# Modulated transformer block with mLSTM, differential attention and routed experts

A Trainium2 kernel in raw Bass, and a series of changes to it. Each change is traced through the code, then its result is given.

The kernel is written as one instruction queue per engine, and explicit semaphores order the queues against each other. The sync queue streams weight chunks through a two-slot `ring`, then reloads the residual rows `x1`, the modulation rows and the expert weights. The tensor engine projects, transposes and accumulates into the eight banks of `PS`; the scalar and vector engines evacuate those banks and compute norms, gates and routing. The expert part runs a run-time number of rounds, each with `PAIRS` passes over two experts: gather, transpose, gate-up matmul, Silu product, down matmul and store. In those loops semaphore counts are compared with thresholds built from the pass index `it` or the round index `r`.

## The inputs

The reference program's inputs, by name, type and shape:

~~~text
x_prompt: float32 [1, 128, 1024]
x_sample: float32 [1, 512, 1024]
cache_k: float32 [1, 1, 128, 4, 2, 64]
cache_v: float32 [1, 1, 128, 4, 128]
state_C: float32 [1, 1, 2, 4, 128, 128]
state_n: float32 [1, 1, 2, 4, 128]
state_m: float32 [1, 1, 2, 4]
c: float32 [1, 1024]
c_ctx: float32 [1024]
w_ada: float32 [1, 1024, 6144]
b_ada: float32 [1, 6144]
norm_mix: float32 [1, 1024]
norm_ffn: float32 [1, 1024]
w_in: float32 [1, 1024, 3600]
b_gate: float32 [1, 16]
mlstm_norm: float32 [1, 512]
diff_norm: float32 [1, 512]
diff_lambda: float32 [1, 4, 64]
w_out: float32 [1, 1024, 1024]
w_route_group: float32 [1, 1024, 4]
b_route_group: float32 [1, 4]
w_route_expert: float32 [1, 1024, 16]
b_route_expert: float32 [1, 16]
w_gate_up: float32 [1, 16, 1024, 512]
w_down: float32 [1, 16, 256, 1024]
final_norm: float32 [1024]
~~~

## The kernel

This version passes the check below. Parts that the changes do not touch are left out, as marked.

~~~python
import math
from contextlib import ExitStack
import numpy as np
import concourse.bass as bass
from concourse import mybir
F32 = mybir.dt.float32
BF16 = mybir.dt.bfloat16
U32 = mybir.dt.uint32
I32 = mybir.dt.int32
ALU = mybir.AluOpType
ACT = mybir.ActivationFunctionType
AX = mybir.AxisListType
P = 128
D = 1024
KD = D // P
CTX = 128
LAT = 512
T = CTX + LAT
NT = T // P
PAST = 128
H = 4
HD = 128
QK = 64
EPS = 1e-6
GRID_W = 64
THETA = 10000.0
LAM_INIT = 0.8 - 0.6 * math.exp(0.0)
OFF = {"mq": 0, "mk": 512, "mv": 1024, "mo": 1536, "gate": 2048, "dq": 2064, "dk": 2576, "dv": 3088}
NG = 4
EG = 4
NE = NG * EG
EH = D // 4
ROUNDS = T // P
BIG = 2.0 ** 99
WIN_ORDER = ["mk", "mq", "mv", "dk", "dq", "dv", "mo"]
ALONE = 3
SMALL = 16
CHUNKS = ([("ada", n * 512) for n in range(4)] + [(w, OFF[w]) for w in WIN_ORDER]
          + [("ada", n * 512) for n in range(4, 12)] + [("out", 0), ("out", 512)])
ADA1, WIN0, ADA2, WOUT = 0, 4, 11, 19
def shape_constants():
# ... lines 42 to 48 left out
    eye4 = np.tile(np.eye(H, dtype=np.float32)[:, None, :], (1, NT, 1))
# ... lines 50 to 58 left out
    misc[:, 16:32] = np.tile(EG - np.arange(EG), NG)
# ... lines 60 to 62 left out
def build(nc, a, out, scratch):
    with ExitStack() as ctx:
        build_body(nc, ctx, a, out, scratch)
def build_body(nc, ctx, a, out, scratch):
    def sb(name, shape, dt=F32):
        return ctx.enter_context(nc.sbuf_tensor(name, shape, dt))
    def sem(name):
        return ctx.enter_context(nc.semaphore(name))
    hT = sb("hT", [P, KD * T])
    PR = sb("PR", [P, 20500])
    HM = sb("HM", [P, NT * 512])
    RING = sb("RING", [P, 2 * KD * 512])
    TMP = sb("TMP", [P, 13076])
    PS = ctx.enter_context(nc.psum_tensor("PS", [P, 8, 512], F32))
# ... lines 77 to 127 left out
    CT = TMP[:, 2048:4112].rearrange("p (d b h v) -> p d b h v", d=2, b=2, h=H)
# ... lines 129 to 176 left out
    zid = sb("zid", [P, ROUNDS * NE], U32)
    x_loaded = [sem(f"x_loaded{t}") for t in range(NT)]
    vec_loaded = sem("vec_loaded")
    small_loaded = sem("small_loaded")
    cache_loaded = sem("cache_loaded")
    bias_loaded = [sem(f"bias_loaded{b}") for b in range(2)]
    bias2_loaded = [sem(f"bias2_loaded{b}") for b in range(2)]
    row_stored = sem("row_stored")
    half_in = [sem(f"half_in{i}") for i in range(4)]
    consts_ready = sem("consts_ready")
    cols_T = sem("cols_T")
    cols_ready = sem("cols_ready")
    silc_ready = sem("silc_ready")
    rstd_ready = sem("rstd_ready")
    xn_ready = sem("xn_ready")
    xnT_done = sem("xnT_done")
    hraw_a = sem("hraw_a")
    hraw_v = sem("hraw_v")
    ada_done = sem("ada_done")
# ... lines 196 to 272 left out
    rank_done = sem("rank_done")
    slots_ready = sem("slots_ready")
    rounds_ready = sem("rounds_ready")
    zid_stored = sem("zid_stored")
    ids_stored = sem("ids_stored")
    idall_in = sem("idall_in")
    idp_ready = sem("idp_ready")
    wg_in = [sem(f"wg_in{b}") for b in range(2)]
    wd_in = [sem(f"wd_in{b}") for b in range(2)]
    xg_in = [sem(f"xg_in{b}") for b in range(2)]
    xg_T = [sem(f"xg_T{b}") for b in range(2)]
    xgT_ready = [sem(f"xgT_ready{b}") for b in range(2)]
    gu_done = [sem(f"gu_done{b}") for b in range(2)]
    sil_ready = [sem(f"sil_ready{b}") for b in range(2)]
    hid_ready = [sem(f"hid_ready{b}") for b in range(2)]
    hid_T = [sem(f"hid_T{b}") for b in range(2)]
    hidT_ready = [sem(f"hidT_ready{b}") for b in range(2)]
    dn_done = [sem(f"dn_done{b}") for b in range(2)]
    yo_ready = [sem(f"yo_ready{b}") for b in range(2)]
# ... lines 292 to 303 left out
    T_NO = {}
# ... lines 305 to 307 left out
    MG = [(0, 0), (1, 0), (0, 1), (1, 4), (0, 2), (1, 3), (0, 3), (1, 2), (0, 4), (1, 1)]
    NMG = len(MG)
    NUPD = NMG - 2
    UNITS = [(h, j) for h in range(H) for j in range(NT)]
    NU = len(UNITS)
    def ada_step(n_):
        q = 2 * (n_ - 4) + 1
        return (q // 4) * NT + 1 + q % 4
    def mix_bank(t):
        return PS[:, 7, :]
    PAIRS = NE // 2
    ADA2_N = list(range(4, 12))
    def keys(t):
        return P if t == 0 else LAT + PAST
    w_dram = {"ada": a["w_ada"][0], "out": a["w_out"][0]}
    @block.sync
    def _(sp):
        for lo, hi, src in ((0, 8, a["c_ctx"]), (8, 16, a["c"][0]), (16, 24, a["norm_mix"][0]),
                            (24, 28, a["mlstm_norm"][0]), (28, 32, a["diff_norm"][0])):
            sp.dma_start(vrows[lo:hi, :], src.rearrange("(k p) -> k p", p=P)).then_inc(vec_loaded, 16)
        sp.dma_start(vrows[32:40, :], a["state_n"][0, 0].rearrange("d h k -> (d h) k")).then_inc(vec_loaded, 16)
        sp.dma_start(ident[:], a["c_ident"]).then_inc(vec_loaded, 16)
        for t in range(NT):
            src = a["x_prompt"][0] if t == 0 else a["x_sample"][0, (t - 1) * P:t * P, :]
            sp.dma_start(x_in[:, t, :], src).then_inc(x_loaded[t], 16)
        for ci, (kind, col) in enumerate(CHUNKS):
            w = w_dram.get(kind, a["w_in"][0]).rearrange("(h k p) n -> h p k n", h=2, p=P)
            if ci >= 2:
                kind2, col2 = CHUNKS[ci - 2]
                if kind2 == "ada":
                    sp.wait_ge(ada_done, col2 // 512 + 1)
                else:
                    sp.wait_ge(mm_done, NT * (WIN_ORDER.index(kind2) + 1))
            for hf in range(2):
                sp.dma_start(ring[:, ci % 2, 4 * hf:4 * hf + 4, :],
                             w[hf, :, :, col:col + 512]).then_inc(half_in[2 * (ci % 2) + hf], 16)
        rows = scratch["mod"]
        sp.wait_ge(mix_ready, NT)
        sp.wait_ge(row_stored, 16 * 2)
        for c in range(2):
            sp.dma_start(g1b[:, c, :], rows[c, 0:D].partition_broadcast(P)).then_inc(g1_loaded, 16)
        sp.wait_ge(outs, 16 * 5)
        sp.wait_ge(row_stored, 16 * 8)
        for c in range(2):
            sp.dma_start(g2b[:, c, :], rows[c, 3 * D:4 * D].partition_broadcast(P)).then_inc(g2_loaded, 16)
        sp.wait_ge(omix, H)
        for t in range(NT):
            src = a["x_prompt"][0] if t == 0 else a["x_sample"][0, (t - 1) * P:t * P, :]
            sp.dma_start(x1[:, t, :], src).then_inc(x_loaded[t], 16)
            if t == 0:
                for s in range(2):
                    for c in range(2):
                        sp.dma_start(mod2[:, s, c, :],
                                     rows[c, D * (1 + s):D * (2 + s)].partition_broadcast(P)).then_inc(mod_loaded, 16)
        sp.dma_start(fnorm[:], a["final_norm"].partition_broadcast(P)).then_inc(fnorm_loaded, 16)
        w_gu = a["w_gate_up"][0].rearrange("e (k p) n -> p e k n", p=P)
        w_dn = a["w_down"][0].rearrange("e (k p) n -> p e k n", p=P)
        for b in range(2):
            sp.dma_start(gub[b], w_gu[:, b]).then_inc(wg_in[b], 16)
            sp.dma_start(dnb[b], w_dn[:, b]).then_inc(wd_in[b], 16)
        sp.wait_ge(rounds_ready, 1)
        n_rounds = sp.value_load(rnd[0:1, 0:1], min_val=1, max_val=ROUNDS)
        with sp.Fori(1, n_rounds * PAIRS) as it:
            first = (it % PAIRS) * 2
            for b in range(2):
                sp.wait_ge(gu_done[b], it + 1)
                sp.dma_start(gub[b], w_gu[:, bass.ds(first + b, 1)].rearrange("p e k n -> p (e k) n")
                             ).then_inc(wg_in[b], 16)
                sp.wait_ge(dn_done[b], it + 1)
                sp.dma_start(dnb[b], w_dn[:, bass.ds(first + b, 1)].rearrange("p e k n -> p (e k) n")
                             ).then_inc(wd_in[b], 16)
        for t in range(NT):
            sp.wait_ge(fin_ready, t + 1)
            dst = out["y_prompt"][0] if t == 0 else out["y_sample"][0, (t - 1) * P:t * P, :]
            sp.dma_start(dst, x1[:, t, :]).then_inc(outs, 16)
        sp.wait_ge(outs, 16 * (NT + 5))
    @block.gpsimd
    def _(pool):
        n = [0]
        def step(ins):
            n[0] += 1
            ins.then_inc(pstep, 1)
            pool.wait_ge(pstep, n[0])
        small = [(masks, a["c_masks"]), (onesf[:], a["c_masks"][:, 3]), (eye4[:], a["c_eye4"]),
# ... lines 392 to 404 left out
        for c in range(2):
            pool.dma_start(ada_b1[:, c, :], bias[c * 512:(c + 1) * 512].partition_broadcast(2)).then_inc(bias_loaded[c], 16)
        assert len(small) == SMALL
        for dst, src in small:
# ... lines 409 to 456 left out
        with pool.Fori(0, n_rounds) as r:
# ... lines 458 to 461 left out
            with pool.Fori(0, PAIRS) as q:
                it = r * PAIRS + q
                for b in range(2):
                    pool.wait_ge(xg_T[b], it + 1)
                nc.gpsimd.tensor_copy(idp[:], idall[:, bass.ds(q * 2, 2)]).then_inc(idp_ready, 1)
                pool.wait_ge(idp_ready, it + 1)
                pool.sem_inc(pool_turn, 1)
                for b in range(2):
# ... lines 470 to 474 left out
            for t in range(NT):
                pool.wait_ge(y_sum, r * NT + (2 if t == 0 else t if t == 1 else t + 1))
                pool.sem_inc(pool_turn, 1)
                for j in range(2):
# ... lines 479 to 482 left out
                pool.wait_ge(pick_in[b], r * (32 * (3 - b)) + 32 * (3 - b))
            pool.sem_inc(pool_turn, 1)
    @block.scalar
    def _(act):
        n = [0]
        def step(ins):
            n[0] += 1
            ins.then_inc(astep, 1)
            act.wait_ge(astep, n[0])
        act.wait_ge(cols_ready, 1)
        nc.scalar.activation(silc[:].rearrange("p k c -> p c k"), cols[:, 0:16].rearrange("p (c k) -> p c k", c=2),
                             ACT.Silu).then_inc(silc_ready, 1)
        for t in range(NT):
            act.wait_ge(x_loaded[t], 16)
            step(nc.scalar.activation(junk, x_in[:, t, :], ACT.Square, accum_out=stat[:, t:t + 1]))
        act.wait_ge(eps_ready, 1)
        step(nc.scalar.activation(stat[:, 8:8 + NT], stat[:, 0:NT], ACT.Ln, scale=1.0 / D, bias=stat[:, 60:61]))
        nc.scalar.activation(stat[:, 16:16 + NT], stat[:, 8:8 + NT], ACT.Exp, scale=-0.5).then_inc(rstd_ready, 1)
        for t in range(NT):
            act.wait_ge(xnT_done, t + 1)
            nc.scalar.activation(hTv[:, 0:4, t * P:(t + 1) * P],
                                 PS[:, 2 * (t % 2), :].rearrange("p (k s) -> p k s", k=4), ACT.Copy).then_inc(hraw_a, 1)
        def win_out(m):
            w, t = WIN_ORDER[m // NT], m % NT
            act.wait_ge(mm_done, m + 1)
            src = PS[:, m % 2, :]
            qs = float(QK) ** -0.5 if w == "dq" else 1.0
            heads = lambda v: v.rearrange("p (h d) -> p h d", h=H)
            if w == "mk":
                nc.scalar.activation(mk_tok[:, t], heads(src), ACT.Copy, scale=float(HD) ** -0.5).then_inc(mm_evac, 1)
            elif w == "mv":
                nc.scalar.activation(mv1[:, t, :, 0:HD], heads(src), ACT.Copy).then_inc(mm_evac, 1)
            elif w == "mo":
                nc.scalar.activation(sgo[:, t], src, ACT.Exp, scale=-1.0).then_inc(mm_evac, 1)
            elif w == "dv":
                nc.scalar.activation(dv_tok[:, t], heads(src), ACT.Copy).then_inc(mm_evac, 1)
                if t == 0:
                    act.wait_ge(mm_evac, m + 1)
                    act.dma_start(out["new_v"][0, 0].rearrange("t h d -> t (h d)"),
                                  PR[:, 7700:8212]).then_inc(outs, 16)
            else:
# ... lines 524 to 526 left out
                if w != "mq" and t > 0:
# ... lines 528 to 530 left out
                    nc.scalar.activation(dst[:, :, 1, :], s4[:, :, 0, :], ACT.Copy, scale=qs)
                nc.scalar.activation(xr[:, rc % 2], src, ACT.Copy, scale=qs).then_inc(mm_evac, 1)
                if w == "dk" and t == 0:
                    act.wait_ge(mm_evac, m + 1)
                    act.dma_start(out["new_k"][0, 0].rearrange("t h m d -> t (h m d)"), xr[:, rc % 2]).then_inc(outs, 16)
                    act.wait_ge(outs, 16)
            if w == "mk" and t == NT - 1:
                act.wait_ge(nabs_f, 1)
                step(nc.scalar.activation(ee, ee, ACT.Exp))
                nc.scalar.activation(ee, ee, ACT.Ln, bias=1.0).then_inc(softp, 1)
            if w == "mv" and t == 0:
                act.wait_ge(coef_args, 1)
                nc.scalar.activation(coef[:], coef[:], ACT.Exp).then_inc(coef_ready, 1)
        for m in range(ALONE * NT):
            win_out(m)
        for g, (d, t) in enumerate(MG):
# ... lines 547 to 551 left out
            for h in range(H):
                ins = nc.scalar.activation(wexp[:, g % 2, h, :], PS[:, 5, h * P:(h + 1) * P], ACT.Exp,
                                           bias=gcol[:, 0, d, t, h:h + 1], scale=-1.0)
            ins.then_inc(w_ready, 1)
            win_out(ALONE * NT + 2 * g)
            if g < 2:
# ... lines 558 to 573 left out
        for u in range(NU + 4):
# ... lines 575 to 607 left out
            if 1 <= u <= NT:
# ... lines 609 to 611 left out
                step(nc.scalar.activation(r4, r4, ACT.Ln, scale=1.0 / HD, bias=stat[:, 60:61]))
                nc.scalar.activation(r4, r4, ACT.Exp, scale=-0.5).then_inc(hn_rstd, 1)
            if 0 <= u - 3 < NT:
                t = u - 3
                act.wait_ge(mix_T, t + 1)
                src = mix_bank(t)
                for hh in range(H):
                    ins = nc.scalar.activation(hTv[:, hh, t * P:(t + 1) * P], src[:, hh * P:(hh + 1) * P], ACT.Copy,
                                               scale=cols[:, 24 + hh:25 + hh])
                ins.then_inc(mix_ready, 1)
            for n_ in range(4, 12):
                if u == ada_step(n_) + 2:
# ... lines 624 to 629 left out
        for t in range(NT + 2):
            if 1 <= t <= NT:
                tt = t - 1
                act.wait_ge(h2_T, tt + 1)
                for k2 in range(2):
                    ins = nc.scalar.activation(hTv[:, 4 * k2:4 * k2 + 4, tt * P:(tt + 1) * P],
                                               PS[:, 4 + k2, :].rearrange("p (k s) -> p k s", k=4), ACT.Copy)
                ins.then_inc(h2T_ready, 1)
            if t >= 2:
                tt = t - 2
                act.wait_ge(route_arg, tt + 1)
                nc.scalar.activation(rt[:, 1, tt, :], rt[:, 1, tt, :], ACT.Exp, accum_out=rs[:, 7, tt:tt + 1])
                nc.scalar.activation(rs[:, 2, tt:tt + 1], rs[:, 2, tt:tt + 1], ACT.Exp).then_inc(route_exp, 1)
            if 1 <= t <= NT:
                act.wait_ge(logT, t)
                if t >= 2:
                    act.wait_ge(route_done, t - 1)
                nc.scalar.activation(lgT[:], PS[0:20, 6, 0:P], ACT.Identity, bias=broute[:]).then_inc(logT_read, 1)
            if t < NT:
                act.wait_ge(x1_ready, 2 * (t + 1))
                step(nc.scalar.activation(junkn, x1[:, t, :], ACT.Square, accum_out=stat[:, t:t + 1]))
                step(nc.scalar.activation(stat[:, 8 + t:9 + t], stat[:, t:t + 1], ACT.Ln, scale=1.0 / D, bias=stat[:, 60:61]))
                nc.scalar.activation(stat[:, 16 + t:17 + t], stat[:, 8 + t:9 + t], ACT.Exp, scale=-0.5).then_inc(n2_rstd, 1)
                act.wait_ge(h2_ready, t + 1)
                act.dma_start(scratch["h2"][t * P:(t + 1) * P, :], h2[:, t % 2, :]).then_inc(h2_stored[t % 2], 16)
        act.wait_ge(rounds_ready, 1)
        n_rounds = act.value_load(rnd[0:1, 0:1], min_val=1, max_val=ROUNDS)
        for b in range(2):
            act.sem_inc(yo_ready[b], 1)
            act.sem_inc(yo_stored[b], 16)
        act.sem_inc(x2_ready, NT)
        with act.Fori(0, n_rounds) as r:
            with act.Fori(0, PAIRS) as q:
                it = r * PAIRS + q
                for b in range(2):
                    act.wait_ge(gu_done[b], it + 2)
                    nc.scalar.activation(sil[:, b, :], PS[:, 4 + b, 0:EH], ACT.Silu).then_inc(sil_ready[b], 1)
                for b in range(2):
                    act.wait_ge(dn_done[b], it + 2)
                    act.wait_ge(yo_stored[b], 16 * it + 16)
                    nc.scalar.activation(yo[:, b, 0:512], PS[:, 2 * b, :], ACT.Copy)
                    nc.scalar.activation(yo[:, b, 512:D], PS[:, 2 * b + 1, :], ACT.Copy).then_inc(yo_ready[b], 1)
                    act.wait_ge(yo_ready[b], it + 2)
                    act.dma_start(scratch["y"][bass.ds(q * 256 + b * P, P), :], yo[:, b, :]).then_inc(yo_stored[b], 16)
            for t in range(NT + 1):
                if t < NT:
# ... lines 676 to 679 left out
                    y0 = ypick[:, t % 2, 0]
                    nc.scalar.activation(y0, y0, ACT.Copy, scale=rs[:, 20, t:t + 1]).then_inc(y_scaled, 1)
                if t >= 1:
                    act.wait_ge(y_sum, r * NT + (t + 2))
                    act.wait_ge(x2_ready, r * NT + (NT + t - 1))
                    nc.scalar.activation(junkn, x1[:, t - 1, :], ACT.Square, accum_out=stat[:, t - 1:t]).then_inc(x2_ready, 1)
        act.wait_ge(x2_ready, n_rounds * NT + NT)
        step(nc.scalar.activation(stat[:, 8:8 + NT], stat[:, 0:NT], ACT.Ln, scale=1.0 / D, bias=stat[:, 60:61]))
        nc.scalar.activation(stat[:, 16:16 + NT], stat[:, 8:8 + NT], ACT.Exp, scale=-0.5).then_inc(fin_rstd, 1)
    @block.vector
    def _(dve):
        n = [0]
        V = nc.vector
        def step(ins):
            n[0] += 1
            ins.then_inc(dstep, 1)
            dve.wait_ge(dstep, n[0])
        V.memset(stat[:, 60:61], EPS).then_inc(eps_ready, 1)
        dve.wait_ge(cols_T, 1)
        V.tensor_copy(cols[:, 0:28], PS[:, 7, 0:28])
        V.tensor_scalar(cols[:, 28:32], PS[:, 7, 28:32], 1.0 - LAM_INIT, None, ALU.mult)
        V.tensor_copy(cols[:, 32:40], PS[:, 7, 32:40]).then_inc(cols_ready, 1)
        dve.wait_ge(rstd_ready, 1)
        for t in range(NT):
            if t >= 2:
                dve.wait_ge(xnT_done, t - 1)
            V.tensor_scalar(xn[:, t % 2, :], x_in[:, t, :], stat[:, 16 + t:17 + t], None, ALU.mult).then_inc(xn_ready, 1)
            if t >= 1:
                dve.wait_ge(xnT_done, t)
# ... lines 709 to 718 left out
        def ada_rows(n_):
            dve.wait_ge(ada_done, n_ + 1)
            if n_ < 4:
                dve.wait_ge(bias_loaded[n_ % 2], 16 * (n_ // 2 + 1))
            else:
                dve.wait_ge(bias2_loaded[n_ % 2], 16 * (n_ // 2 - 1))
            row = (ada_b1 if n_ < 4 else ada_b2)[:, n_ % 2, :]
            last = V.tensor_tensor(row, PS[0:2, 4 + n_ % 2 if n_ < 4 else 5, :], row, ALU.add)
            if n_ in (8, 9):
                step(last)
                last = V.scalar_tensor_tensor(row, row, 1.0, ada_g[:, (n_ - 8) * 512:(n_ - 7) * 512], ALU.add, ALU.mult)
            last.then_inc(ada_row, 1)
# ... lines 731 to 750 left out
        DST = {"mk": mkT, "mq": mqT, "dk": dkT, "dq": dqT}
        def win_evac(m):
            w, t = WIN_ORDER[m // NT], m % NT
            if w not in DST:
                return
            tn = T_NO[m]
            dve.wait_ge(win_T, tn + 1)
            V.tensor_copy(DST[w][:, :, t * P:(t + 1) * P], PS[:, 2 + tn % 2, :].rearrange("p (h s) -> p h s", h=H)
                          ).then_inc(win_Tevac, 1)
# ... lines 760 to 781 left out
                def along(v, d, lo, hi):
                    return v[:, d, lo:hi] if d == 0 else v[:, d, lo:hi][:, ::-1]
# ... lines 784 to 917 left out
        def first_max(src, mx, val, vmax, hot):
            step(V.tensor_reduce(mx, src, AX.X, ALU.max))
            step(V.scalar_tensor_tensor(val, src, mx, prio, ALU.is_equal, ALU.mult))
            step(V.tensor_reduce(vmax, val, AX.X, ALU.max))
            step(V.tensor_scalar(hot, val, vmax, None, ALU.is_equal))
        def route(t):
            R = lambda i: rs[:, i, t:t + 1]
            Q = lambda i: rt[:, i, t, :]
            v16 = lambda i: r16[:, i, t].rearrange("p (g j) -> p g j", g=NG)
            dve.wait_ge(route_done, t + 1)
            step(V.tensor_copy(lgt[:, t], PS[:, 6, 128:148]))
            lg = lgt[:, t, 0:4]
            first_max(lg, R(0), Q(3), R(1), Q(0))
            V.tensor_scalar(Q(1), lg, R(0), None, ALU.subtract)
            gh = Q(0).unsqueeze(2).broadcast_to([P, NG, EG])
            step(V.tensor_tensor(v16(2), lgt[:, t, 4:20].rearrange("p (g j) -> p g j", g=NG), gh, ALU.mult))
            step(V.tensor_reduce(Q(4), v16(2).rearrange("p g j -> p j g"), AX.X, ALU.add))
            first_max(Q(4), R(3), Q(6), R(4), Q(7))
            step(V.scalar_tensor_tensor(Q(8), Q(7), -BIG, Q(4), ALU.mult, ALU.add))
            first_max(Q(8), R(5), Q(10), R(6), Q(11))
            V.tensor_tensor(R(2), R(5), R(3), ALU.subtract).then_inc(route_arg, 1)
            V.tensor_tensor(v16(0), gh, Q(7).unsqueeze(1).broadcast_to([P, NG, EG]), ALU.mult)
            step(V.tensor_tensor(v16(1), gh, Q(11).unsqueeze(1).broadcast_to([P, NG, EG]), ALU.mult))
            V.tensor_tensor(ohb[:, t], r16[:, 0, t], r16[:, 1, t], ALU.add).then_inc(oh_ready, 1)
        def place(t):
            R = lambda i: rs[:, i, t:t + 1]
# ... lines 944 to 958 left out
                step(V.scalar_tensor_tensor(b2, r2, float(k * P), b2, ALU.is_ge, ALU.add))
            V.scalar_tensor_tensor(slot[:, 0:2, t], r2, float(NE), e2, ALU.mult, ALU.add)
            step(V.scalar_tensor_tensor(slot[:, 2:4, t], b2, float(-P), s2, ALU.mult, ALU.add))
            dve.sem_inc(slots_ready, 1)
        for t in range(NT + 2):
            for q in range(2):
                if t < NT:
                    c = min(t, 1)
                    i = 2 * t + q
                    if q == 0:
                        dve.wait_ge(x_loaded[t], 32)
                    dve.wait_ge(o_done, i + 1)
                    step(V.tensor_tensor(mixg[:, q], PS[:, i % 4, :], g1b[:, c, q * 512:(q + 1) * 512], ALU.mult))
                    V.tensor_tensor(x1[:, t, q * 512:(q + 1) * 512], x1[:, t, q * 512:(q + 1) * 512], mixg[:, q],
                                    ALU.add).then_inc(x1_ready, 1)
                if q == 0 and t >= 2:
                    route(t - 2)
            if t < NT:
                dve.wait_ge(n2_rstd, t + 1)
                if t == 0:
                    dve.wait_ge(mod_loaded, 64)
                if t >= 2:
                    dve.wait_ge(h2_stored[t % 2], 16 * (t // 2))
                    dve.wait_ge(h2_T, t - 1)
                step(V.scalar_tensor_tensor(h2[:, t % 2], x1[:, t], stat[:, 16 + t:17 + t], mod2[:, 1, c], ALU.mult, ALU.mult))
                V.tensor_tensor(h2[:, t % 2], h2[:, t % 2], mod2[:, 0, c], ALU.add).then_inc(h2_ready, 1)
            if t >= 2:
                place(t - 2)
        step(V.tensor_reduce(cnt[:, 0:1], PS[:, 7, 80:96], AX.X, ALU.max))
        step(V.tensor_scalar(cnt[:, 1:2], cnt[:, 0:1], float(P), 1.0, ALU.is_gt, ALU.add))
        for k in range(2, ROUNDS):
            step(V.scalar_tensor_tensor(cnt[:, 1:2], cnt[:, 0:1], float(k * P), cnt[:, 1:2], ALU.is_gt, ALU.add))
        step(V.tensor_copy(rnd[:], cnt[:, 1:2]))
        dve.sem_inc(rounds_ready, 1)
        dve.wait_ge(g2_loaded, 32)
        n_rounds = dve.value_load(rnd[0:1, 0:1], min_val=1, max_val=ROUNDS)
        for b in range(2):
            dve.sem_inc(hid_ready[b], 1)
            dve.sem_inc(hidT_ready[b], 1)
        dve.sem_inc(y_sum, 2)
        base = n[0]
        PER_ROUND = 2 + 2 * NT
        with dve.Fori(0, n_rounds) as r:
            with dve.Fori(0, PAIRS) as q:
                it = r * PAIRS + q
                for b in range(2):
                    dve.wait_ge(xg_T[b], it + 2)
                    dve.wait_ge(gu_done[b], it + 1)
                    for k2 in range(2):
                        last = V.tensor_copy(xgT[:, b, 4 * k2:4 * k2 + 4, :],
                                             PS[:, 2 * b + k2, :].rearrange("p (k s) -> p k s", k=4))
                    last.then_inc(xgT_ready[b], 1)
                for b in range(2):
                    dve.wait_ge(sil_ready[b], it + 1)
                    V.tensor_tensor(hid[:, b], sil[:, b], PS[:, 4 + b, EH:2 * EH], ALU.mult).then_inc(hid_ready[b], 1)
                    dve.wait_ge(hid_T[b], it + 1)
                    dve.wait_ge(dn_done[b], it + 1)
                    V.tensor_copy(hidT[:, b], PS[:, 6, 256 * b:256 * b + 256].rearrange("p (k s) -> p k s", k=2)
                                  ).then_inc(hidT_ready[b], 1)
            n[0] = 0
            def rstep(ins):
                n[0] += 1
                ins.then_inc(dstep, 1)
                dve.wait_ge(dstep, r * PER_ROUND + (base + n[0]))
            rstep(V.scalar_tensor_tensor(rs[:, 20:22], rs[:, 16:18], 0.0, rs[:, 9:11], ALU.is_equal, ALU.mult))
# ... lines 1024 to 1043 left out
    def _(pe):
        mm = nc.tensor.matmul
        tr = nc.tensor.transpose
        pe.wait_ge(vec_loaded, 16 * 7)
        tr(PS[:, 7, 0:40], vrows[:], ident[0:40, 0:40]).then_inc(cols_T, 1)
        def xn_T(t):
            pe.wait_ge(xn_ready, t + 1)
            if t >= 2:
                pe.wait_ge(hraw_a, t - 1)
                pe.wait_ge(hraw_v, t - 1)
            for k in range(KD):
                last = tr(PS[:, 2 * (t % 2) + k // 4, (k % 4) * P:(k % 4 + 1) * P], xn[:, t % 2, k * P:(k + 1) * P], ident[:])
            last.then_inc(xnT_done, 1)
        def halves(ci, hf):
            pe.wait_ge(half_in[2 * (ci % 2) + hf], 16 * (ci // 2 + 1))
        def ada(n_, ci):
            if n_ >= 2:
                pe.wait_ge(ada_row, n_ - 1)
            for k in range(KD):
                if k % 4 == 0:
                    halves(ci, k // 4)
                last = mm(PS[0:2, 4 + n_ % 2, :], silc[:, k, :], ring[:, ci % 2, k, :], start=(k == 0), stop=(k == KD - 1))
            last.then_inc(ada_done, 1)
        def ada_cols(n_):
            pe.wait_ge(ada_row, n_ + 1)
            for j in range(4):
                last = tr(PS[:, 6, 2 * (4 * n_ + j):2 * (4 * n_ + j) + 2], ada_b1[:, n_ % 2, j * P:(j + 1) * P], ident[0:2, 0:2])
            last.then_inc(adacol_T, 1)
        pe.wait_ge(silc_ready, 1)
        for n_ in range(4):
            ada(n_, ADA1 + n_)
            for t in range(NT):
                if 3 * n_ <= t < 3 * n_ + 3:
                    xn_T(t)
            if n_ >= 1:
                ada_cols(n_ - 1)
        ada_cols(3)
        pe.wait_ge(h_ready, 1)
        pe.wait_ge(small_loaded, 16 * SMALL)
        for bank, lo, hi in ((6, 0, 512), (7, 512, T)):
            for k in range(KD):
                last = mm(PS[0:16, bank, 0:hi - lo], wgate[:, k, :], hTv[:, k, lo:hi], start=(k == 0), stop=(k == KD - 1))
        last.then_inc(gate_done, 1)
        def proj(m, hf):
            c, t = m // NT, m % NT
            ci = WIN0 + c
            if m >= 2 and hf == 0:
                pe.wait_ge(mm_evac, m - 1)
            if t == 0:
                halves(ci, hf)
            for k in range(4 * hf, 4 * hf + 4):
                last = mm(PS[:, m % 2, :], hTv[:, k, t * P:(t + 1) * P], ring[:, ci % 2, k, :],
                          start=(k == 0), stop=(k == KD - 1))
            if hf == 1:
                last.then_inc(mm_done, 1)
        def heads_T(m):
            if m not in T_NO:
                return
            w, t, tn = WIN_ORDER[m // NT], m % NT, T_NO[m]
            if w in ("dk", "dq") and t > 0:
                pe.wait_ge(roped, tn - (11 if w == "dk" else 12) + 1)
                src = rr[:, (tn - NT) % 2]
            elif w == "mk":
                pe.wait_ge(mm_evac, m + 1)
                src = mk_tok[:, t].rearrange("p h d -> p (h d)")
            else:
                pe.wait_ge(mm_evac, m + 1)
                src = xr[:, (tn - NT) % 2]
            if tn >= 2:
                pe.wait_ge(win_Tevac, tn - 1)
            for h in range(H):
                last = tr(PS[:, 2 + tn % 2, h * P:(h + 1) * P], src[:, h * P:(h + 1) * P], ident[:])
            last.then_inc(win_T, 1)
# ... lines 1117 to 1142 left out
        for g, (d, t) in enumerate(MG):
# ... lines 1144 to 1189 left out
            heads_T(unit_a)
        pe.wait_ge(mm_evac, NT * len(WIN_ORDER))
        pe.wait_ge(win_Tevac, len(T_NO))
        pe.wait_ge(w_ready, NMG)
        pe.wait_ge(num_read, NMG)
        for u in range(NU + 4):
# ... lines 1196 to 1213 left out
            if u % NT == 1 and u > 1:
# ... lines 1215 to 1221 left out
                last.then_inc(pv_done, 1)
                pe.wait_ge(aT_ready, u - 1 if u <= NU else NU)
                mm(PS[:, 3, P:2 * P], dv_tok[:, 0, hh, :], aTc[:, hh % 2, :], start=True, stop=True).then_inc(pvc_done, 1)
            if u % NT == 2 and u > 2:
# ... lines 1226 to 1228 left out
                mm(PS[:, 7, :], onesf[:], osq[:, CTX:T], start=True, stop=True).then_inc(oss_done, 1)
                pe.wait_ge(aT_ready, u - 1 if u <= NU else NU)
                mm(PS[:, 4, P:2 * P], onesf[:], osq[:, 0:CTX], start=True, stop=True).then_inc(ossc_done, 1)
            if u < NU and j >= 1:
                qn = 4 * h + j - 1
                n_, hf = 4 + qn // 2, qn % 2
                ci = ADA2 + n_ - 4
                if hf == 0 and n_ > 4:
                    pe.wait_ge(ada_row, n_)
                halves(ci, hf)
                for k in range(4 * hf, 4 * hf + 4):
                    last = mm(PS[0:2, 5, :], silc[:, k, :], ring[:, ci % 2, k, :], start=(k == 0), stop=(k == KD - 1))
                if hf == 1:
                    last.then_inc(ada_done, 1)
            if 1 <= u <= NU:
                j1 = UNITS[u - 1][1]
                pe.wait_ge(a_ready, u)
                if u >= 2:
                    pe.wait_ge(aT_ready, u - 1)
                if u % NT == 1 and u > 1:
                    pe.wait_ge(osq_ready, u // NT)
                if u % NT == 2 and u > 2:
                    pe.wait_ge(orstd, u // NT)
                for kt in range(1 if j1 == 0 else 5):
# ... lines 1253 to 1269 left out
        for t in range(NT + 2):
            for q in range(2):
# ... lines 1272 to 1287 left out
                if q == 0 and t >= 2:
                    pe.wait_ge(logT_read, t - 1)
                    tr(PS[:, 6, 128:148], lgT[:], ident[0:20, 0:20]).then_inc(route_done, 1)
            if 1 <= t <= NT:
                tt = t - 1
# ... lines 1293 to 1315 left out
        with pe.Fori(0, n_rounds * PAIRS) as it:
            for b in range(2):
                pe.wait_ge(xg_in[b], 16 * it + 16)
                pe.wait_ge(yo_ready[b], it + 1)
                for k in range(KD):
                    last = tr(PS[:, 2 * b + k // 4, (k % 4) * P:(k % 4 + 1) * P], xg[:, b, k * P:(k + 1) * P], ident[:])
                last.then_inc(xg_T[b], 1)
            for b in range(2):
                pe.wait_ge(xgT_ready[b], it + 1)
                pe.wait_ge(wg_in[b], 16 * it + 16)
                pe.wait_ge(hid_ready[b], it + 1)
                for k in range(KD):
                    last = mm(PS[:, 4 + b, :], xgT[:, b, k, :], gub[b][:, k, :], start=(k == 0), stop=(k == KD - 1))
                    if b == 1 and k == 3:
                        pe.wait_ge(hid_ready[0], it + 2)
                        for b_ in range(2):
                            pe.wait_ge(hidT_ready[b_], it + 1)
                        for k_ in range(2):
                            th = tr(PS[:, 6, k_ * P:(k_ + 1) * P], hid[:, 0, k_ * P:(k_ + 1) * P], ident[:])
                        th.then_inc(hid_T[0], 1)
                last.then_inc(gu_done[b], 1)
            for b in range(2):
                pe.wait_ge(hidT_ready[b], it + 2)
                pe.wait_ge(wd_in[b], 16 * it + 16)
                for q in range(2):
                    for k in range(2):
                        last = mm(PS[:, 2 * b + q, :], hidT[:, b, k, :], dnb[b][:, k, q * 512:(q + 1) * 512],
                                  start=(k == 0), stop=(k == 1))
                    if b == 0 and q == 0:
                        pe.wait_ge(hid_ready[1], it + 2)
                        for k_ in range(2):
                            th = tr(PS[:, 6, 256 + k_ * P:256 + (k_ + 1) * P], hid[:, 1, k_ * P:(k_ + 1) * P], ident[:])
                        th.then_inc(hid_T[1], 1)
                last.then_inc(dn_done[b], 1)
_INS = ["x_prompt", "x_sample", "cache_k", "cache_v", "state_C", "state_n", "state_m", "c", "c_ctx", "w_ada", "b_ada",
        "norm_mix", "norm_ffn", "w_in", "b_gate", "mlstm_norm", "diff_norm", "diff_lambda", "w_out", "w_route_group",
        "b_route_group", "w_route_expert", "b_route_expert", "w_gate_up", "w_down", "final_norm"]
_OUTS = {"y_prompt": (1, CTX, D), "y_sample": (1, LAT, D), "new_k": (1, 1, CTX, H, 2, QK), "new_v": (1, 1, CTX, H, HD),
         "new_C": (1, 1, 2, H, HD, HD), "new_n": (1, 1, 2, H, HD), "new_m": (1, 1, 2, H)}
_SCRATCH = {"mod": ((2, 4 * D), F32), "h2": ((T, D), F32), "y": ((NE * P, D), F32), "ids": ((ROUNDS * NE * P, 1), U32)}
def kernel(**inputs):
    import concourse.bacc as _bacc
    from concourse.bass_utils import run_bass_kernel_spmd as _run
    nc = _bacc.Bacc("TRN2", target_bir_lowering=False, num_devices=1)
    arrays = {k: np.ascontiguousarray(inputs[k]) for k in _INS}
    arrays.update(shape_constants())
    a = {k: nc.dram_tensor(f"in_{k}", v.shape, mybir.dt.from_np(v.dtype), kind="ExternalInput").ap() for k, v in arrays.items()}
    o = {k: nc.dram_tensor(f"out_{k}", v, F32, kind="ExternalOutput").ap() for k, v in _OUTS.items()}
    s = {k: nc.dram_tensor(f"scratch_{k}", v, dt, kind="Internal").ap() for k, (v, dt) in _SCRATCH.items()}
    build(nc, a, o, s)
    r = _run(nc, [{f"in_{k}": v for k, v in arrays.items()}], core_ids=[0])
    return tuple(r.results[0][f"out_{k}"] for k in _OUTS)
~~~

## The check

Each version is built for the chip and then run in the instruction-level simulator with its race detector on. The run must end, and the outputs must be finite and agree with the reference within bounds. A version can fail by a data race (a PSUM bank conflict among them), a semaphore race, a deadlock, NaN or inf, wrong values, a read of memory that it has not written, or a refusal by the build. The simulator fills memory that was never written with NaN and refuses most reads of bytes that still belong to an earlier tile.

## Change 1, to the kernel above

~~~diff
--- before.py
+++ after.py
@@ -183,6 +183,7 @@
     bias2_loaded = [sem(f"bias2_loaded{b}") for b in range(2)]
     row_stored = sem("row_stored")
     half_in = [sem(f"half_in{i}") for i in range(4)]
+    chunk_used = sem("chunk_used")
     consts_ready = sem("consts_ready")
     cols_T = sem("cols_T")
     cols_ready = sem("cols_ready")
@@ -279,6 +280,8 @@
     idp_ready = sem("idp_ready")
     wg_in = [sem(f"wg_in{b}") for b in range(2)]
     wd_in = [sem(f"wd_in{b}") for b in range(2)]
+    wg_used = [sem(f"wg_used{b}") for b in range(2)]
+    wd_used = [sem(f"wd_used{b}") for b in range(2)]
     xg_in = [sem(f"xg_in{b}") for b in range(2)]
     xg_T = [sem(f"xg_T{b}") for b in range(2)]
     xgT_ready = [sem(f"xgT_ready{b}") for b in range(2)]
@@ -333,11 +336,7 @@
         for ci, (kind, col) in enumerate(CHUNKS):
             w = w_dram.get(kind, a["w_in"][0]).rearrange("(h k p) n -> h p k n", h=2, p=P)
             if ci >= 2:
-                kind2, col2 = CHUNKS[ci - 2]
-                if kind2 == "ada":
-                    sp.wait_ge(ada_done, col2 // 512 + 1)
-                else:
-                    sp.wait_ge(mm_done, NT * (WIN_ORDER.index(kind2) + 1))
+                sp.wait_ge(chunk_used, ci - 1)
             for hf in range(2):
                 sp.dma_start(ring[:, ci % 2, 4 * hf:4 * hf + 4, :],
                              w[hf, :, :, col:col + 512]).then_inc(half_in[2 * (ci % 2) + hf], 16)
@@ -370,10 +369,10 @@
         with sp.Fori(1, n_rounds * PAIRS) as it:
             first = (it % PAIRS) * 2
             for b in range(2):
-                sp.wait_ge(gu_done[b], it + 1)
+                sp.wait_ge(wg_used[b], it)
                 sp.dma_start(gub[b], w_gu[:, bass.ds(first + b, 1)].rearrange("p e k n -> p (e k) n")
                              ).then_inc(wg_in[b], 16)
-                sp.wait_ge(dn_done[b], it + 1)
+                sp.wait_ge(wd_used[b], it)
                 sp.dma_start(dnb[b], w_dn[:, bass.ds(first + b, 1)].rearrange("p e k n -> p (e k) n")
                              ).then_inc(wd_in[b], 16)
         for t in range(NT):
@@ -661,6 +660,13 @@
         with act.Fori(0, n_rounds) as r:
             with act.Fori(0, PAIRS) as q:
                 it = r * PAIRS + q
+                for b in range(2):
+                    act.wait_ge(xg_T[b], it + 2)
+                    act.wait_ge(gu_done[b], it + 1)
+                    for k2 in range(2):
+                        ins = nc.scalar.activation(xgT[:, b, 4 * k2:4 * k2 + 4, :],
+                                                   PS[:, 2 * b + k2, :].rearrange("p (k s) -> p k s", k=4), ACT.Copy)
+                    ins.then_inc(xgT_ready[b], 1)
                 for b in range(2):
                     act.wait_ge(gu_done[b], it + 2)
                     nc.scalar.activation(sil[:, b, :], PS[:, 4 + b, 0:EH], ACT.Silu).then_inc(sil_ready[b], 1)
@@ -1002,13 +1008,6 @@
             with dve.Fori(0, PAIRS) as q:
                 it = r * PAIRS + q
                 for b in range(2):
-                    dve.wait_ge(xg_T[b], it + 2)
-                    dve.wait_ge(gu_done[b], it + 1)
-                    for k2 in range(2):
-                        last = V.tensor_copy(xgT[:, b, 4 * k2:4 * k2 + 4, :],
-                                             PS[:, 2 * b + k2, :].rearrange("p (k s) -> p k s", k=4))
-                    last.then_inc(xgT_ready[b], 1)
-                for b in range(2):
                     dve.wait_ge(sil_ready[b], it + 1)
                     V.tensor_tensor(hid[:, b], sil[:, b], PS[:, 4 + b, EH:2 * EH], ALU.mult).then_inc(hid_ready[b], 1)
                     dve.wait_ge(hid_T[b], it + 1)
@@ -1072,6 +1071,8 @@
         pe.wait_ge(silc_ready, 1)
         for n_ in range(4):
             ada(n_, ADA1 + n_)
+            pe.wait_ge(ada_done, n_ + 1)
+            pe.sem_inc(chunk_used, 1)
             for t in range(NT):
                 if 3 * n_ <= t < 3 * n_ + 3:
                     xn_T(t)
@@ -1096,6 +1097,9 @@
                           start=(k == 0), stop=(k == KD - 1))
             if hf == 1:
                 last.then_inc(mm_done, 1)
+                if t == NT - 1:
+                    pe.wait_ge(mm_done, m + 1)
+                    pe.sem_inc(chunk_used, 1)
         def heads_T(m):
             if m not in T_NO:
                 return
@@ -1240,6 +1244,8 @@
                     last = mm(PS[0:2, 5, :], silc[:, k, :], ring[:, ci % 2, k, :], start=(k == 0), stop=(k == KD - 1))
                 if hf == 1:
                     last.then_inc(ada_done, 1)
+                    pe.wait_ge(ada_done, n_ + 1)
+                    pe.sem_inc(chunk_used, 1)
             if 1 <= u <= NU:
                 j1 = UNITS[u - 1][1]
                 pe.wait_ge(a_ready, u)
@@ -1334,6 +1340,8 @@
                             th = tr(PS[:, 6, k_ * P:(k_ + 1) * P], hid[:, 0, k_ * P:(k_ + 1) * P], ident[:])
                         th.then_inc(hid_T[0], 1)
                 last.then_inc(gu_done[b], 1)
+                pe.wait_ge(gu_done[b], it + 2)
+                pe.sem_inc(wg_used[b], 1)
             for b in range(2):
                 pe.wait_ge(hidT_ready[b], it + 2)
                 pe.wait_ge(wd_in[b], 16 * it + 16)
@@ -1347,6 +1355,8 @@
                             th = tr(PS[:, 6, 256 + k_ * P:256 + (k_ + 1) * P], hid[:, 1, k_ * P:(k_ + 1) * P], ident[:])
                         th.then_inc(hid_T[1], 1)
                 last.then_inc(dn_done[b], 1)
+                pe.wait_ge(dn_done[b], it + 2)
+                pe.sem_inc(wd_used[b], 1)
 _INS = ["x_prompt", "x_sample", "cache_k", "cache_v", "state_C", "state_n", "state_m", "c", "c_ctx", "w_ada", "b_ada",
         "norm_mix", "norm_ffn", "w_in", "b_gate", "mlstm_norm", "diff_norm", "diff_lambda", "w_out", "w_route_group",
         "b_route_group", "w_route_expert", "b_route_expert", "w_gate_up", "w_down", "final_norm"]
~~~

The tensor engine now counts freed weight buffers on chunk_used, wg_used and wd_used for the sync engine's waits, and the xgT copies move from the vector engine to the scalar engine. Two things are to be checked: whether each new count is reached only after the last matmul reading that buffer, and whether the scalar queue's new order keeps xgT and its PS banks ordered without a wait cycle.

`chunk_used` rises by 4 in the first ada loop, by 7 in `proj` (once per chunk, at `t == NT - 1`) and by 8 in the second ada group: 19. Each `pe.sem_inc` stands behind `pe.wait_ge(ada_done, n_ + 1)` or `pe.wait_ge(mm_done, m + 1)`, the count that chunk's last matmul raises on completion. Chunk `ci` overwrites chunk `ci - 2` and waits for `ci - 1`; `ci` = 20 needs 19. `wg_used[b]` and `wd_used[b]` become `it + 1` behind this pass's `gu_done[b]` and `dn_done[b]`. The sync loop starts at 1, so its threshold `it` means pass `it - 1` has finished reading.

On the scalar queue both `xgT` copies precede Silu and `yo`. The tensor engine refills those banks past `pe.wait_ge(yo_ready[b], it + 1)`, and its down matmuls follow `pe.wait_ge(xgT_ready[b], it + 1)`. `act.wait_ge(gu_done[b], it + 1)` protects the old `xgT`. Both `xg_T` increments precede any gate matmul, and the pause for `hid_ready[0]` needs, of this pass's gate matmuls, only `gu_done[0]`, already raised. No circle forms.

Verdict: it passes the check.

Result: the version passed the check.

## Change 2, on top of change 1

~~~diff
--- before.py
+++ after.py
@@ -1343,17 +1343,17 @@
                 pe.wait_ge(gu_done[b], it + 2)
                 pe.sem_inc(wg_used[b], 1)
             for b in range(2):
+                pe.wait_ge(hid_ready[b], it + 2)
+                pe.wait_ge(hidT_ready[b], it + 1)
+                for k in range(2):
+                    last = tr(PS[:, 6, 256 * b + k * P:256 * b + (k + 1) * P], hid[:, b, k * P:(k + 1) * P], ident[:])
+                last.then_inc(hid_T[b], 1)
                 pe.wait_ge(hidT_ready[b], it + 2)
                 pe.wait_ge(wd_in[b], 16 * it + 16)
                 for q in range(2):
                     for k in range(2):
                         last = mm(PS[:, 2 * b + q, :], hidT[:, b, k, :], dnb[b][:, k, q * 512:(q + 1) * 512],
                                   start=(k == 0), stop=(k == 1))
-                    if b == 0 and q == 0:
-                        pe.wait_ge(hid_ready[1], it + 2)
-                        for k_ in range(2):
-                            th = tr(PS[:, 6, 256 + k_ * P:256 + (k_ + 1) * P], hid[:, 1, k_ * P:(k_ + 1) * P], ident[:])
-                        th.then_inc(hid_T[1], 1)
                 last.then_inc(dn_done[b], 1)
                 pe.wait_ge(dn_done[b], it + 2)
                 pe.sem_inc(wd_used[b], 1)
~~~

The tensor engine's down-projection loop now transposes hid[:, b] for each b before that b's matmuls, in place of the hid[:, 1] transposes among the matmuls of b = 0. Two things are to be checked: whether the wait on hid_ready[1] ahead of its transposes can always be met, and whether every write of PS[:, 6, :] and increment of hid_T[b] stays in step with the vector engine's hidT copies.

Before its down loop the tensor engine has raised `gu_done[1]`, so the scalar engine can fill `sil[:, 1, :]`. The vector engine writes `hid[:, 1]` after its `hidT[:, 0]` copy, and that copy needs `hid_T[0]`, raised by the block `if b == 1 and k == 3:`. Nothing there needs this pass's down matmuls, so the wait on `hid_ready[1]` can be met.

That same block still transposes `hid[:, 0]` into columns 0 to 255 of bank 6. In pass 0 its increment of `hid_T[0]` releases the vector copy, which raises `hidT_ready[0]` from 1 to 2 on finishing. The new code at `b` = 0 asks only for `hidT_ready[0]` at 1, the value `dve.sem_inc(hidT_ready[b], 1)` supplied before the rounds; `hid_ready[0]` is already 2. It rewrites bank 6 with no order against the copy reading it. By the Trainium skill (PSUM), such a write and read collide in hardware.

`hid_T[0]` also rises twice per pass, so pass 1's copy is released early; the collision comes one pass sooner.

Verdict: it fails with a data race.

Result: the version failed with a data race.

~~~text
PsumBankConflict: PSUM bank conflict (core 0): PE WRITE(PS) and the earlier DVE READ(PS) both use PSUM bank 6, partitions 0-31, and nothing orders them: the earlier instruction is DVE instruction #596 and engine PE is only synchronized with DVE instructions through #595. Two engines may not access one 2048-byte PSUM bank within the same 32-partition quadrant at the same time, reads included and whether or not their bytes overlap (here partitions 0-127 on DVE and 0-127 on PE): the bank is one single-ported RAM per partition and the hardware does not arbitrate. On trn2 the NEFF runs to completion and NRT reports TRAINIUM_NC_ERROR_TYPE_PSUM_COLLISION (NRT_EXEC_COMPLETED_WITH_ERR, code 1004), a colliding read can return corrupted data and a colliding Activation or DVE write is mostly dropped; measured for every pairing of a PE write, an Activation read or write and a DVE read or write in one block, clean across quadrants and across banks. Order the two with a semaphore wait, or put them on different banks. (neuron-cc's scheduler fences such pairs, in a pass concourse does not run; Tile serializes the accesses to each PSUM bank.)
[cut]
~~~

## Change 3, on top of change 1

~~~diff
--- before.py
+++ after.py
@@ -981,8 +981,6 @@
                     route(t - 2)
             if t < NT:
                 dve.wait_ge(n2_rstd, t + 1)
-                if t == 0:
-                    dve.wait_ge(mod_loaded, 64)
                 if t >= 2:
                     dve.wait_ge(h2_stored[t % 2], 16 * (t // 2))
                     dve.wait_ge(h2_T, t - 1)
@@ -996,7 +994,6 @@
             step(V.scalar_tensor_tensor(cnt[:, 1:2], cnt[:, 0:1], float(k * P), cnt[:, 1:2], ALU.is_gt, ALU.add))
         step(V.tensor_copy(rnd[:], cnt[:, 1:2]))
         dve.sem_inc(rounds_ready, 1)
-        dve.wait_ge(g2_loaded, 32)
         n_rounds = dve.value_load(rnd[0:1, 0:1], min_val=1, max_val=ROUNDS)
         for b in range(2):
             dve.sem_inc(hid_ready[b], 1)
~~~

The vector engine no longer waits on mod_loaded before computing the first h2 tile, nor on g2_loaded before the expert rounds. Two things are to be checked: whether the remaining waits order all four mod2 loads before the first read of mod2, and whether they order both g2b loads before the first read of g2b.

The sync queue issues the load of `x1[:, 0, :]`, then inside `if t == 0:` four `mod2` loads that take `mod_loaded` to 16, 32, 48 and 64; the third fills `mod2[:, 1, 0, :]`. At `t` = 0, `c` is 0, and the first `h2` instruction multiplies by `mod2[:, 1, c]`. Ahead of it in this loop stand `dve.wait_ge(x_loaded[t], 32)`, `dve.wait_ge(o_done, i + 1)` and `dve.wait_ge(n2_rstd, t + 1)`. They count the `x1` load issued before `mod2`, the output projection, and the scalar engine's Exp, which itself follows the vector adds through `x1_ready`. None counts a `mod2` transfer, so the read is unordered against a load in flight.

Both `g2b` loads are issued before every `x1` reload. All these transfers have 128 as their slowest dimension, hence 16 engines each. By the Trainium skill (DMA), an engine's semaphore increment lands only after that engine's earlier writes, so `x_loaded[0]` at 32 covers `g2b`. The race is on `mod2`, in the first `h2` tile.

Verdict: it fails with a data race.

Result: the version failed with a data race.

~~~text
RaceCondition: Single-core race (core 0)
READ(TMP) without proper synchronization with prior op WRITE(TMP) that updates mod_loaded to 48, but this READ only waited on mod_loaded >= 0. The prior op is SDMA packets on HWDGE queue of SP (qSPDynamicHW) engines 0,1,2,3,4,5,6,7,8,9,10,11,12,13,14,15 (#61 on engine 0).
Prior Instruction I-137 :  SP DMACopy out=[dt.float32@TMP_set+7168:[[13076, 128], [1, 1024]]] in=[dt.float32@scratch_mod_set+2048:[[0, 128], [1, 1024]]] queue=qSPDynamicHW mode=Copy oob_is_err=True cce_op=AluOpType.bypass single_packet=False ant_dge_precooked=True  update:S[mod_loaded]+=16
[cut]
~~~

## Change 4, on top of change 1

~~~diff
--- before.py
+++ after.py
@@ -488,15 +488,16 @@
             n[0] += 1
             ins.then_inc(astep, 1)
             act.wait_ge(astep, n[0])
+        for t in range(NT):
+            act.wait_ge(x_loaded[t], 16)
+            step(nc.scalar.activation(junk, x_in[:, t, :], ACT.Square, accum_out=stat[:, t:t + 1]))
+            if t == 0:
+                act.wait_ge(eps_ready, 1)
+            step(nc.scalar.activation(stat[:, 8 + t:9 + t], stat[:, t:t + 1], ACT.Ln, scale=1.0 / D, bias=stat[:, 60:61]))
+            nc.scalar.activation(stat[:, 16 + t:17 + t], stat[:, 8 + t:9 + t], ACT.Exp, scale=-0.5).then_inc(rstd_ready, 1)
         act.wait_ge(cols_ready, 1)
         nc.scalar.activation(silc[:].rearrange("p k c -> p c k"), cols[:, 0:16].rearrange("p (c k) -> p c k", c=2),
                              ACT.Silu).then_inc(silc_ready, 1)
-        for t in range(NT):
-            act.wait_ge(x_loaded[t], 16)
-            step(nc.scalar.activation(junk, x_in[:, t, :], ACT.Square, accum_out=stat[:, t:t + 1]))
-        act.wait_ge(eps_ready, 1)
-        step(nc.scalar.activation(stat[:, 8:8 + NT], stat[:, 0:NT], ACT.Ln, scale=1.0 / D, bias=stat[:, 60:61]))
-        nc.scalar.activation(stat[:, 16:16 + NT], stat[:, 8:8 + NT], ACT.Exp, scale=-0.5).then_inc(rstd_ready, 1)
         for t in range(NT):
             act.wait_ge(xnT_done, t + 1)
             nc.scalar.activation(hTv[:, 0:4, t * P:(t + 1) * P],
~~~

The scalar engine now computes Square, Ln and Exp tile by tile, increments rstd_ready once per tile, and does this before the Silu that fills silc. Two things are to be checked: whether the later silc_ready leaves every wait between the engines satisfiable, and whether the vector engine's wait on rstd_ready covers each stat[:, 16 + t:17 + t] that it reads for xn.

The five scalar tiles wait on `x_loaded[t]` and `eps_ready`, which come from the sync queue and the vector engine's first memset. `cols_ready` follows `cols_T`, which the tensor engine raises before `pe.wait_ge(silc_ready, 1)`. No tile waits on the tensor engine, so `silc_ready` arrives later but every wait can be met.

`rstd_ready` now reaches 1 after tile 0's Exp and 5 after all tiles. The vector engine has one `dve.wait_ge(rstd_ready, 1)` ahead of its loop, and the `xnT_done` wait before `xn` starts at `t` = 2. At `t` = 1 it therefore reads `stat[:, 17:18]` with only tile 0 covered. By the Trainium skill (VectorE), 2048 fp32 elements take 1227 ns in `tensor_scalar`, so the 1024 of `t` = 0 take less than that. On ScalarE, tile 1's Square takes about 1040 ns, its Ln about 280 ns and its Exp about 186 ns, and Square also waits for `x_loaded[1]`.

The column is still unwritten when read. `x_in[:, 1, :]` loses its ordering in the same instruction, but that load precedes the Square, so the column stays missing longer.

Verdict: it reads memory that it has not written, or goes out of bounds.

Result: the version read memory that it had not written, or went out of bounds.

~~~text
RuntimeError: Attempt to read data for sbuf tensor stat (id: 30) accessed memory that's uninitialized
~~~
